# A change to a kernel

A Trainium2 kernel in raw Bass for eight cores. Each change is traced through the code before it is run; then its result is given, and at the end why.

## The inputs

From the reference program:

~~~python
D_MODEL = 1024
BATCH = 16
SEQ = 4096
DEPTH = 2
HEAD_DIM = 64
ATTN_WIDTH = D_MODEL // 2
N_Q_HEADS = ATTN_WIDTH // HEAD_DIM
N_KV_HEADS = max(N_Q_HEADS // 4, 1)
Q_PER_KV = N_Q_HEADS // N_KV_HEADS
KV_WIDTH = N_KV_HEADS * HEAD_DIM
WINDOW = 128
BLOCK = 128
CHUNK = 128
SGU_GROUP_DIM = 128
SGU_WIDTH = D_MODEL // 2
SGU_GROUPS = SGU_WIDTH // SGU_GROUP_DIM
ALPHA = (2.0 * DEPTH) ** 0.25
BETA = (8.0 * DEPTH) ** -0.25
LN_EPS = 1e-5
SPLITS = (ATTN_WIDTH, KV_WIDTH, KV_WIDTH, ATTN_WIDTH,
          SGU_WIDTH, SGU_WIDTH, SGU_WIDTH, D_MODEL, D_MODEL)
IN_COLS = sum(SPLITS)
kernel_name = "hybrid_swa_sink_sgu_gated_deepnorm"
def setup_inputs(seed: int = 0) -> dict:
    key = jax.random.key(seed)
    ks = jax.random.split(key, 16)
    L, D = DEPTH, D_MODEL
    x = jax.random.normal(ks[0], (BATCH, SEQ, D), jnp.float32)
    ln_in_g = 1.0 + 0.05 * jax.random.normal(ks[1], (D,), jnp.float32)
    ln_in_b = 0.02 * jax.random.normal(ks[2], (D,), jnp.float32)
    col_scale = jnp.concatenate([
        jnp.ones((ATTN_WIDTH + KV_WIDTH,), jnp.float32),
        jnp.full((KV_WIDTH,), BETA, jnp.float32),
        jnp.ones((ATTN_WIDTH,), jnp.float32),
        jnp.full((SGU_WIDTH,), BETA, jnp.float32),
        jnp.ones((2 * SGU_WIDTH + 2 * D,), jnp.float32)])
    w_in = jax.random.normal(ks[3], (L, D, IN_COLS), jnp.float32) * (D ** -0.5) * col_scale
    b_in = 0.02 * jax.random.normal(ks[4], (L, IN_COLS), jnp.float32)
    sinks = 0.5 * jax.random.normal(ks[5], (L, N_Q_HEADS), jnp.float32)
    vn_g = 1.0 + 0.05 * jax.random.normal(ks[6], (L, SGU_WIDTH), jnp.float32)
    vn_b = 0.02 * jax.random.normal(ks[7], (L, SGU_WIDTH), jnp.float32)
    w_s = jax.random.normal(ks[8], (L, SGU_GROUPS, CHUNK, CHUNK), jnp.float32) * (CHUNK ** -0.5)
    b_s = 1.0 + 0.1 * jax.random.normal(ks[9], (L, SGU_GROUPS, CHUNK), jnp.float32)
    p_a = jax.random.normal(ks[10], (L, ATTN_WIDTH, D), jnp.float32) * (ATTN_WIDTH ** -0.5) * BETA
    p_b = jax.random.normal(ks[11], (L, SGU_WIDTH, D), jnp.float32) * (SGU_WIDTH ** -0.5) * BETA
    w_out = jax.random.normal(ks[12], (L, D, D), jnp.float32) * (D ** -0.5) * BETA
    b_out = 0.02 * jax.random.normal(ks[13], (L, D), jnp.float32)
    ln_g = 1.0 + 0.05 * jax.random.normal(ks[14], (L, D), jnp.float32)
    ln_b = 0.02 * jax.random.normal(ks[15], (L, D), jnp.float32)
    return {"x": x, "ln_in_g": ln_in_g, "ln_in_b": ln_in_b, "w_in": w_in, "b_in": b_in,
            "sinks": sinks, "vn_g": vn_g, "vn_b": vn_b, "w_s": w_s, "b_s": b_s,
            "p_a": p_a, "p_b": p_b, "w_out": w_out, "b_out": b_out,
            "ln_g": ln_g, "ln_b": ln_b}
~~~

## The kernel

This version passes the check below. Parts that the changes do not touch are left out, as marked.

~~~python
import contextlib
import numpy as np
import concourse.bass as bass
import concourse.mybir as mybir
from concourse.bass_utils import run_bass_kernel_spmd
F32 = mybir.dt.float32
BF16 = mybir.dt.bfloat16
U16 = mybir.dt.uint16
AF = mybir.ActivationFunctionType
ALU = mybir.AluOpType
AX = mybir.AxisListType.X
D = 1024
ALPHA = 4.0 ** 0.25
# ... lines 14 to 16 left out
S_Q, S_KV, S_VB, S_U, S_GB, S_GA, S_RA, S_RB, S_PB, S_PA, S_WO = 0, 1, 2, 3, 4, 5, 6, 8, 10, 11, 12
# ... lines 18 to 20 left out
EARLY = 4
B_Q, B_K, B_U, B_GB, B_GA, B_R, N_BIAS = 0, 4, 5, 9, 13, 17, 33
class Event:
    def __init__(self, sem, per=1):
        self.sem, self.per = sem, per
    def __call__(self, s, i=0):
        return self.sem, self.per * s + i + 1
class Own:
    def __init__(self, sem):
        self.sem, self.n = sem, 0
    def up(self):
        self.n += 1
        return self.sem
# ... lines 34 to 36 left out
    def wait_ge(self, sem, n):
        if n > self.met.get(sem, 0):
            self.e.wait_ge(sem, n)
            self.met[sem] = n
class Banks:
    POOLS = {"A": (0, 1, 2), "S": (3, 4, 5), "G": (5, 6, 7), "W": (0, 1, 2, 3, 4), "X": (5,), "O": (6,), "T": (7,),
             "S2": (3, 4, 5, 7), "Q2": (0, 1, 2, 3, 4, 5, 7), "W2": (0, 1, 2, 3, 4, 5, 6, 7)}
    def __init__(self):
        self.n, self.taken, self.emptied, self.of, self.was = 0, [0] * 8, [None] * 8, {}, {}
    def take(self, pool, tile, emptied):
        b = min(self.POOLS[pool], key=lambda i: self.taken[i])
        self.n += 1
        before = self.was[tile] = self.emptied[b]
        self.taken[b], self.emptied[b], self.of[tile] = self.n, emptied, b
        return b, before
class Slabs:
    def __init__(self, stages):
        ns = len(stages)
        self.key, self.slot, self.first, self.at, self.fills, self.before, self.last_stage = [], [], [], {}, {}, [], []
# ... lines 56 to 63 left out
        for n, (s, k) in enumerate(seq):
# ... lines 65 to 67 left out
            seen.add(lk)
# ... lines 69 to 77 left out
        for i, count in enumerate((2, 1, 6)):
            for _ in range(count):
# ... lines 80 to 113 left out
    def retire(self, slot):
        self.retired.add(slot)
        if slot in self.free:
            self.free.remove(slot)
def build(n_tok, seq_len):
# ... lines 119 to 138 left out
    def sb(name, shape, dt=F32):
        return es.enter_context(nc.sbuf_tensor(name, list(shape), dt))
# ... lines 141 to 152 left out
    tRb = sb("tRb", [128, 8, 512], BF16)
# ... lines 154 to 162 left out
    gb = sb("gb", [128, 6, D])
# ... lines 164 to 179 left out
    mvi = [sb("mv_i%d" % i, [128, 4, 2]) for i in range(2)]
    smp, smv = sb("sm_p", [128, 3, 4]), sb("sm_v", [128, 3, 4])
    smi = [sb("sm_i%d" % i, [128, 3, 4]) for i in range(2)]
    ps = [es.enter_context(nc.psum_tensor("ps%d" % i, [128, 512], F32)) for i in range(8)]
    psX = ps[5][:].bitcast(BF16)
    psP = ps[7][:].bitcast(BF16)
    def flat(t):
        return t.rearrange("p a b -> p (a b)")
    slotv = [ring[:, i, :] for i in range(4)] + [
        flat(gb[:, 2:4, :]).bitcast(BF16), flat(gb[:, 4:6, :]).bitcast(BF16),
        PT[:].rearrange("p a b h k -> p (a b h k)"), flat(tRb[:]), flat(stg[:]).bitcast(BF16)]
# ... lines 191 to 194 left out
    def gT(i, kc):
        o = 2 * N_BIAS + i * 8 + kc
        return cs[:, o:o + 1]
    def vng(l, g):
        o = 2 * N_BIAS + 48 + l * 4 + g
        return cs[:, o:o + 1]
    stages = []
    for i in range(NT // 2):
        stages += [(2 * i, 0), (2 * i + 1, 0), (2 * i, 1), (2 * i + 1, 1)]
    NS = len(stages)
    slabs = Slabs(stages)
    banks = Banks()
    def sem(name):
        return es.enter_context(nc.semaphore(name))
    def event(name, per=1):
        return Event(sem(name), per)
    q_mm, k_mm, v_mm, vb_mm = event("q_mm", 4), event("k_mm"), event("v_mm"), event("vb_mm", 4)
    u_mm, gb_mm, ga_mm, r_mm = event("u_mm", 4), event("gb_mm", 4), event("ga_mm", 4), event("r_mm", 16)
    pb_mm, pa_mm, o_mm = event("pb_mm", 8), event("pa_mm", 8), event("o_mm", 8)
    t_mm, sg_mm, sc_mm = event("t_mm", 4), event("sg_mm", 4), event("sc_mm", 16)
# ... lines 215 to 221 stand in the diff
    vap_ev, vai_ev, vav_ev = event("vap_ev", 2), event("vai_ev", 2), event("vav_ev", 2)
    vn_ev, ug_ev, mix_ev, yb_ev = event("vn_ev", 4), event("ug_ev", 4), event("mix_ev", 4), event("yb_ev", 4)
    nm_ev, es_ev, rc_ev = event("nm_ev", 16), event("es_ev", 4), event("rc_ev", 4)
    pt_ev, pvx_ev, v_ev = event("pt_ev", 8), event("pvx_ev", 4), event("v_ev")
    pbx_ev, pax_ev, sum_ev = event("pbx_ev", 8), event("pax_ev", 8), event("sum_ev", 8)
    rh_ev, cc_ev, rb_ev, set_ev = event("rh_ev", 8), event("cc_ev", 2), event("rb_ev"), event("set_ev")
    fva_ev, fnb_ev, fz_ev = event("fva_ev"), event("fnb_ev"), event("fz_ev")
    vo = Own(sem("dve_own"))
    rsp_ev, rsi_ev, rsv_ev = event("rsp_ev", 2), event("rsi_ev", 2), event("rsv_ev", 2)
    pn_ev, kc_ev, lg_ev, lg0_ev = event("pn_ev", 8), event("kc_ev", 2), event("lg_ev", 4), event("lg0_ev", 4)
    msk_ev, frs_ev, fg_ev = event("msk_ev"), event("frs_ev"), event("fg_ev")
    po = Own(sem("pool_own"))
    d_ring, d_cast = [sem("d_ring%d" % i) for i in range(9)], [sem("d_cast%d" % i) for i in range(9)]
    d_keep = [sem("d_keep%d" % i) for i in range(9)]
    d_xr = [[sem("d_xr%d_%d" % (i, j)) for j in range(4)] for i in range(2)]
    d_y = [[sem("d_y%d_%d" % (i, j)) for j in range(4)] for i in range(2)]
    d_yf = [sem("d_yf%d" % i) for i in range(8)]
    d_stg = [sem("d_stg%d" % i) for i in range(2)]
    d_pk = [sem("d_pk%d" % i) for i in range(2)]
# ... lines 241 to 273 left out
    def mid_order(s):
        if s in PAIRS:
            return [("vb", s), ("u", s), ("vb", s + 1), ("u", s + 1), ("gb", s), ("gb", s + 1), ("ga", s), ("ga", s + 1)]
        return [] if s - 1 in PAIRS else [("vb", s), ("u", s), ("gb", s), ("ga", s)]
# ... lines 278 to 281 left out
    def late(s):
# ... lines 283 to 286 left out
        return ("vb", 2), ("vb", 3), ("u", 0), ("u", 2), ("gb", 0)
    def gain_at(s, here):
        out = []
        if s > 1:
            at = (("out", 0), ("out", 1), ("out", 2), ("out", 3))
            if s == 2:
                at = (("2vb", 0), ("2u", 0), ("2gb", 0), ("2ga", 0))
            if s == 3:
                at = (("out", 0), ("out", 2), ("pb", 1), ("q", 1))
            out += [(s - 2, j) for j in range(4) if at[j] == here]
        if s == NS - 1:
            at = (("gb", 0), ("gb", 2), ("ga", 0), ("ga", 2))
            out += [(s - 1, j) for j in range(4) if at[j] == here]
        return out
    def put_at(s, here):
        out = []
        if s > 3 and stages[s - 2][1] == 1:
            at = (("vb", 0), ("vb", 1), ("vb", 2), ("u", 0))
            out += [(s - 2, j) for j in range(4) if at[j] == here]
        if s == NS - 1:
            at = (("ga", 0), ("ga", 2), ("r", 0), ("r", 2))
            out += [(s - 1, j) for j in range(4) if at[j] == here]
        return out
    def brings_x(s):
        return s + 2 < NS and s > 0 and stages[s + 2][1] == 0
    def x_late(s):
# ... lines 313 to 320 stand in the diff
        pv = [j for j in range(4) if 4 * j + 8 + o == i]
        turn = [j for j in range(4) if 4 * j + 6 + o == i]
        norm = [j for j in range(4) if 4 * j + 3 == i]
        sc = [(j, c) for j in range(4) for c in range(4) if 4 * j - 1 + c == i]
        return pv, turn, norm, sc
    def p_turned(s, j):
        return d_pk[j % 2], 16 * (2 * (s - EARLY) + j // 2 + 1)
    def last_pv(s):
        return "q", 0 if s < EARLY else 1
    def residual_in(s, j):
        if stages[s][1] == 1:
            return lg_ev(s - 2, j)
        if s < 2:
            return lg0_ev(s, j)
        return rh_ev(stages[s][0] - 2, 2 * j + 1)
    def turn_at(s, here):
        if s in PAIRS:
            at = (("u", 1), ("u", 2), ("u", 3), ("u", 3)) if s == 0 else (("u", 0), ("u", 1), ("u", 2), ("u", 3))
        else:
            at = (("pb", 0), ("pb", 2), ("pb", 4), ("pb", 6))
        return [(s + 1, i) for i in range(4) if at[i] == here and s < NS - 1]
    def turned(s, j):
        return d_xt[j], 16 * (s - EARLY)
    def tensor(e):
        w = Waits(e)
        def wide(s, pool="W2"):
            return "W" if s < EARLY else pool
        def features(s, k, col, tile, mm, emptied, pool="W", wd=512):
            n = slabs.at[s, k]
            b, freed = banks.take(pool, tile, emptied)
            if freed:
                w.wait_ge(*freed)
            w.wait_ge(*landed(n))
            sl, xT = slab8(n, wd), xT2[s % 2]
            for kc in range(8):
                w.wait_ge(*x_ev(s, kc))
                i = e.matmul(ps[b][:], sl[:, kc, col * 128:(col + 1) * 128], xT[:, kc, :], start=kc == 0, stop=kc == 7)
            i.then_inc(mm.sem)
        def turn_x(s, kc2):
            b, freed = banks.take("X", ("t", s, kc2), x_ev(s, 2 * kc2 + 1))
            if freed:
                w.wait_ge(*freed)
            for h in range(2):
                kc = 2 * kc2 + h
                for j in range(4):
                    w.wait_ge(*xb_ev(s, j))
                    i = e.transpose(out=psX[:, h * 512 + j * 128:h * 512 + (j + 1) * 128],
                                    in_=xbf[:, j, kc * 128:(kc + 1) * 128], identity=ident[:])
            i.then_inc(t_mm.sem)
        def sgu_consts(l):
            b, freed = banks.take("T" if l == 0 else "O", ("cc", l), cc_ev(l, 1))
            if freed:
                w.wait_ge(*freed)
            w.wait_ge(msk_ev.sem, MSK_SGU1 if l else MSK_SGU0)
            w.wait_ge(d_scr[l], 48)
            for g in range(4):
                i = e.matmul(ps[b][:, g * 128:(g + 1) * 128], scr[l][:, 512 + g * 128:512 + (g + 1) * 128],
                             scr[l][:, g * 128:(g + 1) * 128], start=True, stop=True)
            i.then_inc(cc_mm.sem)
        def q_part(s):
            for c in range(4):
                features(s, S_Q, c, ("q", s, c), q_mm, q_ev(s, c), pool=wide(s, "Q2"))
                if s > 0:
                    extra(s - 1, ("q", c))
        def kv_part(s):
            features(s, S_KV, 0, ("k", s), k_mm, k_ev(s, 1), pool=wide(s), wd=256)
            n = slabs.at[s, S_KV]
            b, freed = banks.take(wide(s), ("v", s), v_ev(s))
            w.wait_ge(*freed)
            sl, xT = slab8(n, 256), xT2[s % 2]
            for j in range(4):
                for kc in range(8):
                    i = e.matmul(ps[b][:, j * 128:(j + 1) * 128], xT[:, kc, j * 128:(j + 1) * 128], sl[:, kc, 128:256],
                                 start=kc == 0, stop=kc == 7)
            i.then_inc(v_mm.sem)
        def out_part(s):
# ... lines 397 to 409 stand in the diff
            b, freed = banks.take(wide(s), ("vb", s, j), vb_ev(s, j))
            if freed:
                w.wait_ge(*freed)
            w.wait_ge(*landed(n))
            sl, xT = slab8(n), xT2[s % 2]
            if s < EARLY:
                w.wait_ge(set_ev.sem, SET_ALL)
                w.wait_ge(d_vbb, 32)
                e.matmul(ps[b][:], row0[:], vbb[l][:], start=True, stop=False)
            else:
                w.wait_ge(pre_ev.sem, 4 * (s - EARLY) + j + 1)
            for kc in range(8):
                w.wait_ge(*x_ev(s, kc))
                i = e.matmul(ps[b][:], xT[:, kc, j * 128:(j + 1) * 128], sl[:, kc, :], start=False, stop=kc == 7,
                             skip_group_check=s >= EARLY)
            i.then_inc(vb_mm.sem)
        def sgu(s, g):
            l = stages[s][1]
            b, freed = banks.take("G", ("sg", s, g), mix_ev(s, g))
            if freed:
                w.wait_ge(*freed)
            w.wait_ge(*cc_ev(l, 1))
            hat = tRa[:, 0:4, :] if second_of_pair(s) else vnh[:]
            for j in range(4):
                w.wait_ge(*vn_ev(s, j))
                i = e.matmul(ps[b][:, j * 128:(j + 1) * 128], hat[:, j, g * 128:(g + 1) * 128], wT_bf[l][:, g, :],
                             start=True, stop=True)
            i.then_inc(sg_mm.sem)
        def scores(s, j, c):
            l = stages[s][1]
            b, freed = banks.take("S" if s < EARLY else "S2", ("sc", s, j, c), p_ev(s, 8 * j + 2 * c + 1))
            if freed:
                w.wait_ge(*freed)
# ... lines 443 to 446 left out
            e.matmul(ps[b][:], qT[:, j, c, :], kpad[l][:, :, j * 128:(j + 2) * 128], start=True,
                     stop=True).then_inc(sc_mm.sem)
        def turn(s, j):
            b, freed = banks.take("T", ("tu", s, j), pt_ev(s, 2 * j + 1))
            if freed:
                w.wait_ge(*freed)
# ... lines 453 to 458 left out
        def pv(s, j):
            l = stages[s][1]
            b, freed = banks.take("O", ("pv", s, j), pvx_ev(s, j))
            if freed:
                w.wait_ge(*freed)
            w.wait_ge(*v_ev(s))
            first = 0 if s < EARLY else 1
            for n, kb in enumerate((first, 1 - first)):
                w.wait_ge(*pt_ev(s, 2 * j + n))
                for hk in range(2):
                    i = e.matmul(ps[b][64 * hk:64 * hk + 64, :], vbuf[l][:, j + kb, 64 * hk:64 * hk + 64],
# ... lines 470 to 472 left out
        def attn(s, i):
            pvs, turns, _, scs = attn_at(s, i)
            for j in pvs:
                pv(s, j)
            if s < EARLY:
# ... lines 478 to 481 left out
        def merge(s, k, m):
            n = slabs.at[s, k]
            mm, out, src = (pb_mm, pbx_ev, gbT2[s % 2]) if k == S_PB else (pa_mm, pax_ev, gaT2[s % 2])
            b, freed = banks.take("W" if k == S_PB else wide(s), (k, s, m), out(s, m))
            w.wait_ge(*freed)
            w.wait_ge(*landed(n))
            sl = slab4(n)
            for kc in range(4):
                if k == S_PB:
                    w.wait_ge(*yb_ev(s, kc))
                else:
                    w.wait_ge(*pvx_ev(s, 3))
                i = e.matmul(ps[b][:], sl[:, kc, m * 128:(m + 1) * 128], src[:, kc, :], start=kc == 0, stop=kc == 3)
            i.then_inc(mm.sem)
        def extra(s, here):
# ... lines 497 to 501 left out
            if s == 0 and here == ("2gb", 2):
# ... lines 503 to 511 left out
        for s in range(NS):
            if s > 0:
                out_part(s - 1)
            for part, m in mid_order(s):
                for c in range(4):
                    if part == "vb":
                        vb_tile(m, c)
                    if part == "u":
                        features(m, S_U, c, ("u", m, c), u_mm, u_ev(m, c), pool=wide(m))
                    if part == "gb":
                        features(m, S_GB, c, ("gb", m, c), gb_mm, gb_ev(m, c), pool=wide(m))
# ... lines 523 to 530 left out
            for m in range(8):
# ... lines 532 to 534 left out
                else:
                    if s < EARLY:
# ... lines 537 to 547 left out
    def scalar(e):
        w = Waits(e)
        def norm(out, src, sm, j):
            return e.activation(out=out, in_=src, func=AF.Identity, bias=sm[:, 2, j:j + 1], scale=sm[:, 1, j:j + 1])
        def x_apply(s, j):
            w.wait_ge(*nbi_ev(s, j // 2))
            w.wait_ge(*rsi_ev(s, j // 2))
            norm(xbf[:, j, :], xres[:, s, j, :], smi[s], j).then_inc(xb_ev.sem)
        def x_apply_late(s, j):
            t = stages[s][0]
            w.wait_ge(*nbi_ev(t, j // 2))
            w.wait_ge(*rsi_ev(t, j // 2))
            w.wait_ge(d_stg[j % 2], 16 * (2 * (t - 2) + j // 2 + 1))
            if s - 1 > EARLY:
                w.wait_ge(*turned(s - 1, j))
            norm(xbf[:, j, :], stg[:, j % 2, :], smi[t % 2], j).then_inc(xb_ev.sem)
        def to_bf(s, j):
            if stages[s][1] == 0:
                w.wait_ge(*nbp_ev(s, j // 2))
                w.wait_ge(*rsp_ev(s, j // 2))
                if s == 0:
                    w.wait_ge(*cc_ev(1, 1))
                if s + 1 > EARLY:
                    w.wait_ge(*turned(s + 1, j))
                norm(xbf[:, j, :], xres[:, s % 2, j, :], smp, j).then_inc(xb_ev.sem)
        def seed(s, j):
            tile = "vb", s, j
# ... lines 575 to 580 stand in the diff
            d = xres[:, s % 2, j, :]
            norm(d, d, smp, j).then_inc(sec_ev.sem)
        def x_out(s, kc2):
            gi, xT = 2 * stages[s][1], xT2[s % 2]
            w.wait_ge(*t_mm(s, kc2))
            for h in range(2):
                kc = 2 * kc2 + h
                e.activation(out=xT[:, kc, :], in_=psX[:, h * 512:(h + 1) * 512], func=AF.Identity,
                             bias=gT(gi + 1, kc), scale=gT(gi, kc)).then_inc(x_ev.sem)
        def x_gain(s, kc2):
            gi, xT = 2 * stages[s][1], xT2[s % 2]
            for j in range(4):
                w.wait_ge(*turned(s, j))
            for kc in (2 * kc2, 2 * kc2 + 1):
                e.activation(out=xT[:, kc, :], in_=xT[:, kc, :], func=AF.Identity, bias=gT(gi + 1, kc),
                             scale=gT(gi, kc)).then_inc(x_ev.sem)
        def q_part(s):
            l = stages[s][1]
            for c in range(4):
                w.wait_ge(*q_mm(s, c))
                e.activation(out=qT[:, :, c, :], in_=ps[banks.of["q", s, c]][:].rearrange("p (j q) -> p j q", j=4),
                             func=AF.Identity, bias=bfm(l, B_Q + c)).then_inc(q_ev.sem)
                if s > 0:
                    extra(s - 1, ("q", c))
        def kv_part(s):
# ... lines 606 to 609 left out
            b = banks.of["k", s]
            for hk in range(2):
                r = slice(64 * hk, 64 * hk + 64)
                e.activation(out=kpad[l][r, hk, 128:640], in_=ps[b][r, :], func=AF.Identity,
                             bias=cs[r, l * N_BIAS + B_K:l * N_BIAS + B_K + 1]).then_inc(k_ev.sem)
        def scores(s, j, c):
            q, b = j % 2, banks.of["sc", s, j, c]
            o = ps[b][:].rearrange("p (h b k) -> p h b k", h=2, b=2)
            w.wait_ge(*nm_ev(s, 4 * j + c))
            if s == 0:
                w.wait_ge(*rb_ev(0))
            if s >= EARLY and j > 1:
                w.wait_ge(*p_turned(s, j - 2))
            elif s > EARLY:
                w.wait_ge(*p_turned(s - 1, j + 2))
            for hk in range(2):
                i = 2 * c + hk
                e.activation(out=Pq[:, q, hk * 4 + c, :], in_=o[:, hk, 1, :], func=AF.Exp, scale=0.125,
                             bias=nmx[:, q, i:i + 1], accum_out=den[:, q, i:i + 1]).then_inc(p_ev.sem)
        def attn(s, i):
            _, _, norms, scs = attn_at(s, i)
# ... lines 631 to 635 left out
        def extra(s, here):
# ... lines 637 to 640 left out
            for s1, kc2 in turn_at(s, here):
                if s < EARLY:
# ... lines 643 to 650 left out
            if brings_x(s):
                for j in range(2):
                    if here == (("pa", 1), ("pa", 3))[j]:
                        x_apply_late(s + 2, j)
            if s < 2:
                for j in range(4):
                    if here == RES_APP[j]:
                        d = xres[:, s, j, :]
                        w.wait_ge(*xb_ev(s, j))
                        norm(d, d, smi[s], j).then_inc(app_ev.sem)
# ... lines 661 to 682 left out
        for s in range(NS):
            l = stages[s][1]
            if s >= EARLY:
# ... lines 686 to 691 left out
            for part, m in mid_order(s):
                for c in range(4):
                    b = banks.of[part, m, c]
                    if part == "vb":
# ... lines 696 to 698 left out
                        if m == 2:
                            w.wait_ge(*rb_ev(1))
                        e.activation(out=vbg[:, c, :], in_=ps[b][:], func=AF.Gelu_apprx_tanh).then_inc(vb_ev.sem)
                    if part == "u":
                        w.wait_ge(*u_mm(m, c))
                        out = uT[:, c, :]
                        if second_of_pair(m):
                            out = tRa[:, 4 + c, :]
                            w.wait_ge(*(cc_ev(0, 1) if m == 1 else sum_ev(m - 2, 7)))
                        elif m > 0:
                            w.wait_ge(*yb_ev(m - 1 if m > 4 else m - 2, 3))
                        e.activation(out=out, in_=ps[b][:], func=AF.Gelu_apprx_tanh, bias=bfm(l, B_U + c)).then_inc(u_ev.sem)
                    if part == "gb":
                        w.wait_ge(*gb_mm(m, c))
                        e.activation(out=gbT2[m % 2][:, c, :], in_=ps[b][:], func=AF.Silu,
                                     bias=bfm(l, B_GB + c)).then_inc(gb_ev.sem)
                    if part == "ga":
                        w.wait_ge(*ga_mm(m, c))
                        e.activation(out=gaT2[m % 2][:, c, :], in_=ps[b][:], func=AF.Silu,
                                     bias=bfm(l, B_GA + c)).then_inc(ga_ev.sem)
                    extra(s, place(s, part, m, c))
            attn(s, -1)
            for i in range(16):
                w.wait_ge(*r_mm(s, i))
                if s in PAIRS and i >= 4:
                    w.wait_ge(*yb_ev(s + 1, 3))
                if s == 0 and i == 8:
                    w.wait_ge(*kept(slabs.at[0, S_U]))
                e.activation(out=(tRa if i < 8 else tRb)[:, i % 8, :], in_=ps[banks.of["r", s, i]][:], func=AF.Tanh,
                             bias=halfb[:, l, i:i + 1], scale=0.5).then_inc(r_ev.sem)
                attn(s, i)
                extra(s, ("r", i))
            for m in range(8):
                extra(s, ("pb", m))
            if s + 1 < NS:
# ... lines 734 to 741 stand in the diff
            w.wait_ge(*fnb_ev(0, j))
            norm(d, d, smp, j).then_inc(fin_ev.sem)
        w.wait_ge(*fz_ev(0, 1))
        d = xres[:, s % 2, 3, 512:1024]
        r0 = stages[s][0] * 512 + 3 * 128
        e.dma_start(out=y_d[r0:r0 + 128, 512:1024], in_=d).then_inc(d_yf[7], 16)
    def vector(e):
        w = Waits(e)
        def stats(src, j):
            e.bn_stats(out=st[:, j, 0:6], in_=src[:, 0:512]).then_inc(vo.up())
            e.bn_stats(out=st[:, j, 6:12], in_=src[:, 512:1024]).then_inc(vo.up())
        def gather(mv, j, n=12):
            w.wait_ge(vo.sem, vo.n)
            e.bn_aggr(out=mv[:, j, :], in_=st[:, j, 0:n]).then_inc(vo.up())
        def variance(mv, sm, j0, eps, done):
            w.wait_ge(vo.sem, vo.n)
            e.tensor_scalar(out=sm[:, 0, j0:j0 + 2], in0=mv[:, j0:j0 + 2, 1], scalar1=eps, scalar2=None,
                            op0=ALU.add).then_inc(done.sem)
        def shift(mv, sm, j0, done):
            e.scalar_tensor_tensor(out=sm[:, 2, j0:j0 + 2], in0=mv[:, j0:j0 + 2, 0], scalar=-1.0, op0=ALU.mult,
                                   in1=sm[:, 1, j0:j0 + 2], op1=ALU.mult).then_inc(done.sem)
        def shift_out(s, j0):
            w.wait_ge(*rsp_ev(s, j0 // 2))
            if s > 0:
                w.wait_ge(*sec_ev(s - 1, j0 + 1))
            shift(mvp, smp, j0, nbp_ev)
        def x_stats(t, j0, x):
            for j in (j0, j0 + 1):
                stats(x[:, j, :], j)
                gather(mvi[t % 2], j)
            variance(mvi[t % 2], smi[t % 2], j0, EPS, vai_ev)
        def x_stats_late(t, j0):
            for j in (j0, j0 + 1):
                w.wait_ge(d_stg[j % 2], 16 * (2 * (t - 2) + j // 2 + 1))
                stats(stg[:, j % 2, :], j)
# ... lines 777 to 784 stand in the diff
            e.tensor_copy(out=flat(wT_bf[l][:]), in_=scr[l][:, 0:512]).then_inc(cc_ev.sem)
            w.wait_ge(*cc_mm(l))
            e.tensor_tensor(out=flat(Cc[l][:]), in0=ps[banks.of["cc", l]][:], in1=scr[l][:, 1024:1536],
                            op=ALU.add).then_inc(cc_ev.sem)
        def resid_bias(l):
            i = 2 * l + 1
            w.wait_ge(d_bo[l], 16)
            w.wait_ge(d_row[l], 32)
            e.scalar_tensor_tensor(out=gb[:, i, :], in0=bo[l], scalar=1.0 / ALPHA, op0=ALU.mult, in1=gb[:, i, :],
# ... lines 794 to 802 stand in the diff
                for h in range(2):
                    add_out(s, j, h)
                w.wait_ge(*z_ev(s, 2 * j + 1))
                stats(xres[:, s % 2, j, :], j)
                gather(mvp, j)
                if j % 2 == 1:
                    variance(mvp, smp, j - 1, 4.0 * EPS, vap_ev)
                extra(s + 1, ("out", j))
                if j == 2:
                    shift_out(s, 0)
        def hat(s, j0):
            w.wait_ge(*rsv_ev(s, j0 // 2))
            if s == 1:
                w.wait_ge(*cc_mm(0))
            to = tRa[:, 0:4, :] if second_of_pair(s) else vnh[:]
            for j in (j0, j0 + 1):
                e.tensor_scalar(out=to[:, j, :], in0=vbg[:, j, :], scalar1=mvv[:, j, 0:1], scalar2=smv[:, 1, j:j + 1],
                                op0=ALU.subtract, op1=ALU.mult).then_inc(vn_ev.sem)
        def gated(s, g):
            u = tRa[:, 4:8, :] if second_of_pair(s) else uT[:]
            w.wait_ge(*mix_ev(s, g))
            w.wait_ge(*ug_ev(s, g))
            e.tensor_tensor(out=gbT2[s % 2][:, g, :], in0=mixed[:, g % 2, :], in1=u[:, g, :],
                            op=ALU.mult).then_inc(yb_ev.sem)
        def scores(s, j, c):
            q = j % 2
            o = ps[banks.of["sc", s, j, c]][:].rearrange("p (h b k) -> p h b k", h=2, b=2)
# ... lines 830 to 834 left out
            e.copy_predicated(out=o[:, :, 1, :], mask=upper[:].bitcast(U16).rearrange("p (h k) -> p h k", h=2),
                              data=sel).then_inc(vo.up())
            w.wait_ge(vo.sem, vo.n)
            m = nmx[:, q, 2 * c:2 * c + 2]
            e.tensor_reduce(out=m, in_=o[:, :, 1, :], axis=AX, op=ALU.max, negate=True).then_inc(vo.up())
            w.wait_ge(vo.sem, vo.n)
            si = stages[s][1] * 8 + 2 * c
            e.scalar_tensor_tensor(out=m, in0=m, scalar=0.125, op0=ALU.mult, in1=nsink[:, si:si + 2],
                                   op1=ALU.min).then_inc(nm_ev.sem)
        def attn(s, i):
# ... lines 845 to 848 left out
            for j in turns:
                if s < EARLY:
# ... lines 851 to 853 left out
            for j in norms:
                q = j % 2
                w.wait_ge(*nm_ev(s, 4 * j + 3))
                e.tensor_tensor(out=esk[:, q, :], in0=nmx[:, q, :], in1=sink[:, l * 8:l * 8 + 8],
                                op=ALU.add).then_inc(es_ev.sem)
                w.wait_ge(*p_ev(s, 8 * j + 7))
                w.wait_ge(*ek_ev(s, j))
                e.tensor_tensor(out=den[:, q, :], in0=den[:, q, :], in1=esk[:, q, :], op=ALU.add).then_inc(vo.up())
                w.wait_ge(vo.sem, vo.n)
# ... lines 863 to 865 left out
        def mask(s, j):
# ... lines 867 to 870 left out
            for kb in range(2):
                e.tensor_tensor(out=PT[:, j % 2, kb, :, :], in0=psP.rearrange("p (h k) -> p h k", h=8),
                                in1=tri[:, kb, :].unsqueeze(1).to_broadcast([128, 8, 128]),
                                op=ALU.mult).then_inc(pt_ev.sem)
        def mask_turned(s, j):
            w.wait_ge(*p_turned(s, j))
            for n, kb in enumerate((1, 0)):
                if n == 1:
                    w.wait_ge(*pt_ev(s, 2 * j))
                e.tensor_tensor(out=PT[:, j % 2, kb, :, :], in0=PT[:, j % 2, 0, :, :],
                                in1=tri[:, kb, :].unsqueeze(1).to_broadcast([128, 8, 128]),
                                op=ALU.mult).then_inc(pt_ev.sem)
        def weigh(s, j):
# ... lines 884 to 886 left out
            e.tensor_tensor(out=ga, in0=ps[banks.of["pv", s, j]][:].rearrange("p (c q) -> p c q", c=4), in1=ga,
                            op=ALU.mult).then_inc(pvx_ev.sem)
        def merge_b(s, m):
            w.wait_ge(*pb_mm(s, m))
            w.wait_ge(*r_ev(s, 8 + m))
            e.scalar_tensor_tensor(out=tRb[:, m, :], in0=tRb[:, m, :], scalar=1.0, op0=ALU.add,
                                   in1=ps[banks.of[S_PB, s, m]][:], op1=ALU.mult).then_inc(pbx_ev.sem)
        def merge_a(s, m):
            w.wait_ge(*pa_mm(s, m))
            w.wait_ge(*r_ev(s, m))
            e.scalar_tensor_tensor(out=tRa[:, m, :], in0=tRa[:, m, :], scalar=1.0, op0=ALU.add,
                                   in1=ps[banks.of[S_PA, s, m]][:], op1=ALU.mult).then_inc(pax_ev.sem)
            w.wait_ge(*pax_ev(s, m))
            e.tensor_tensor(out=tRb[:, m, :], in0=tRa[:, m, :], in1=tRb[:, m, :], op=ALU.add).then_inc(sum_ev.sem)
        def kv_part(s):
            l = stages[s][1]
            w.wait_ge(*v_mm(s))
            w.wait_ge(d_vbc, 32)
            if carries(s):
                w.wait_ge(*kc_ev(carried[s], 1))
            e.tensor_tensor(out=vbuf[l][:, 1:5, :], in0=ps[banks.of["v", s]][:].rearrange("p (j d) -> p j d", j=4),
                            in1=vbc[l][:].unsqueeze(1).to_broadcast([128, 4, 128]), op=ALU.add).then_inc(v_ev.sem)
        def residual_half(s, i):
            t, j, c = stages[s][0], i // 2, slice(i % 2 * 512, (i % 2 + 1) * 512)
# ... lines 911 to 923 stand in the diff
                    if here == ("vb", j0 + 1):
                        for j in (j0, j0 + 1):
                            w.wait_ge(d_xr[1][j], 16)
                        x_stats(1, j0, xres[:, 1, :, :])
                        x_shift(1, j0)
                if here == ("u", 1):
                    sgu_consts(0)
                if here == ("2gb", 2):
                    sgu_consts(1)
                if here == ("2ga", 1):
                    resid_bias(0)
            if s == 1 and here == ("q", 2):
                resid_bias(1)
            x_at = x_late(s)
            if x_at:
                t = stages[s + 1][0]
                if here == x_at[0]:
                    x_stats_late(t, 2)
                if here == x_at[1]:
                    x_shift(t, 2)
            if brings_x(s):
# ... lines 945 to 947 left out
                if here == ("pa", 1):
                    x_shift(t, 0)
            if s > 1 and stages[s][1] == 0:
                for i in range(8):
                    if here == RES_HALF[i]:
# ... lines 953 to 959 left out
        for j0 in (0, 2):
            for j in (j0, j0 + 1):
                w.wait_ge(d_xr[0][j], 16)
            x_stats(0, j0, xres[:, 0, :, :])
            x_shift(0, j0)
        e.memset(row0[:], 0.0).then_inc(vo.up())
        w.wait_ge(vo.sem, vo.n)
# ... lines 967 to 974 left out
        e.tensor_scalar(out=nsink[:], in0=sink[:], scalar1=-1.0, scalar2=None, op0=ALU.mult)
        w.wait_ge(d_cs, 16)
        for l in range(2):
            e.tensor_scalar(out=halfb[:, l, :], in0=cs[:, l * N_BIAS + B_R:l * N_BIAS + B_R + 16], scalar1=0.5,
                            scalar2=None, op0=ALU.mult).then_inc(set_ev.sem)
        kv_part(0)
        for s in range(NS):
# ... lines 982 to 984 left out
            for part, m in mid_order(s):
                for c in range(4):
                    if part == "vb":
                        w.wait_ge(*vb_ev(m, c))
                        e.bn_stats(out=st[:, c, 0:6], in_=vbg[:, c, :]).then_inc(vo.up())
# ... lines 990 to 994 left out
                    if part == "gb":
                        u = tRa[:, 4 + c, :] if second_of_pair(m) else uT[:, c, :]
                        w.wait_ge(*gb_ev(m, c))
                        e.tensor_tensor(out=u, in0=u, in1=gbT2[m % 2][:, c, :], op=ALU.mult).then_inc(ug_ev.sem)
                    if part == "ga":
# ... lines 1000 to 1004 left out
                        e.scalar_tensor_tensor(
                            out=mixed[:, c % 2, :].rearrange("p (j t) -> p j t", j=4),
                            in0=ps[banks.of["sg", m, c]][:].rearrange("p (j t) -> p j t", j=4), scalar=vng(l, c),
                            op0=ALU.mult, in1=Cc[l][:, c, :].unsqueeze(1).to_broadcast([128, 4, 128]),
                            op1=ALU.add).then_inc(mix_ev.sem)
# ... lines 1010 to 1028 left out
            for m in range(8):
                merge_a(s, m)
                extra(s, ("pa", m))
# ... lines 1032 to 1034 left out
        buf = s % 2
        def half(j, h):
            return xres[:, buf, j, h * 512:(h + 1) * 512]
        def finish(j):
            w.wait_ge(*frs_ev(0, j))
            e.scalar_tensor_tensor(out=smp[:, 2, j:j + 1], in0=mvp[:, j, 0:1], scalar=-1.0, op0=ALU.mult,
                                   in1=smp[:, 1, j:j + 1], op1=ALU.mult).then_inc(fnb_ev.sem)
        def centre(j, h):
            e.scalar_tensor_tensor(out=half(j, h), in0=half(j, h), scalar=mvp[:, j, 0:1], op0=ALU.subtract,
                                   in1=gb[:, 4, h * 512:(h + 1) * 512], op1=ALU.mult).then_inc(vo.up())
        def scale(j, h):
            w.wait_ge(*frs_ev(0, j))
            e.scalar_tensor_tensor(out=half(j, h), in0=half(j, h), scalar=smp[:, 1, j:j + 1], op0=ALU.mult,
                                   in1=gb[:, 5, h * 512:(h + 1) * 512], op1=ALU.add).then_inc(fz_ev.sem)
        for j in range(4):
            for h in range(2):
                add_out(s, j, h)
                w.wait_ge(*z_ev(s, 2 * j + h))
                e.bn_stats(out=st[:, j, 6 * h:6 * h + 6], in_=half(j, h)).then_inc(vo.up())
            gather(mvp, j)
            w.wait_ge(vo.sem, vo.n)
            w.wait_ge(*sec_ev(s - 1, 3))
            e.tensor_scalar(out=smp[:, 0, j:j + 1], in0=mvp[:, j, 1:2], scalar1=4.0 * EPS, scalar2=None,
                            op0=ALU.add).then_inc(fva_ev.sem)
# ... lines 1059 to 1064 left out
        w.wait_ge(vo.sem, vo.n)
        scale(3, 0)
        scale(3, 1)
        centre(2, 1)
        w.wait_ge(vo.sem, vo.n)
        scale(2, 1)
    def gpsimd(e):
        w = Waits(e)
        def cast(point):
            for n in slabs.fills.get(point, ()):
                if not slabs.first[n]:
                    continue
                l, k = slabs.key[n]
                if n in (0, 3):
                    for j in range(4):
                        w.wait_ge(d_xr[n // 3][j], 16)
                was = slabs.before[n]
                if was is not None:
                    w.wait_ge(*worn(was))
                    if slabs.first[was]:
                        w.wait_ge(*kept(was))
                slot = slabs.slot[n]
                e.dma_start(out=slotv[slot][:, 0:width(k)], in_=wpk[l, k][:, 0:width(k)]).then_inc(d_cast[slot], 16)
        def rstd(sm, j0, done):
            e.tensor_tensor(out=sm[:, 1, j0:j0 + 2], in0=sm[:, 0, j0:j0 + 2], in1=neghalf[:],
                            op=ALU.pow).then_inc(done.sem)
        def x_rstd(t, j0):
            w.wait_ge(*vai_ev(t, j0 // 2))
            if t > 1:
                w.wait_ge(*xb_ev((t - 2) // 2 * 4 + t % 2, 3))
            rstd(smi[t % 2], j0, rsi_ev)
        def gain(buf, j, i, done):
# ... lines 1097 to 1105 stand in the diff
            e.affine_select(out=m, in_=m, pattern=[[0, 4], [1, 128]], compare_op=ALU.is_ge, fill=0.0, base=0,
                            channel_multiplier=-1).then_inc(msk_ev.sem)
        def extra(s, here):
            if s == 0:
                for j0 in (0, 2):
                    if here == ("vb", j0 + 1):
                        x_rstd(1, j0)
                if here == ("2gb", 0):
                    sgu_mask(1)
            for s1, j in gain_at(s, here):
# ... lines 1116 to 1123 stand in the diff
                x_rstd(stages[s + 1][0], 2)
            if brings_x(s) and here == ("q", 1):
                x_rstd(stages[s + 2][0], 0)
            if s < 2:
                for j in range(4):
# ... lines 1129 to 1135 stand in the diff
                q = j % 2
                w.wait_ge(*rc_ev(s, j))
                for hk in range(2):
                    p = Pq[:, q, hk * 4:hk * 4 + 4, :]
                    r = rcp[:, q, :].rearrange("p (c h) -> p h c", h=2)[:, hk, :]
                    e.tensor_tensor(out=p, in0=p, in1=r.unsqueeze(2).to_broadcast([128, 4, 128]),
                                    op=ALU.mult).then_inc(pn_ev.sem)
        def kv_part(s):
            if carries(s):
                l, b = stages[s][1], before(s)
                w.wait_ge(*sc_mm(b, 15))
                w.wait_ge(*k_ev(b, 1))
                e.tensor_copy(out=kpad[l][:, :, 0:128], in_=kpad[l][:, :, 512:640]).then_inc(kc_ev.sem)
                w.wait_ge(*pv_mm(b, 3))
                w.wait_ge(*v_ev(b))
                e.tensor_copy(out=vbuf[l][:, 0, :], in_=vbuf[l][:, 4, :]).then_inc(kc_ev.sem)
        w.wait_ge(set_ev.sem, SET_IDENT)
        e.affine_select(out=ident[:], in_=ident[:], pattern=[[1, 128]], compare_op=ALU.is_equal, fill=0.0, base=0,
                        channel_multiplier=-1).then_inc(msk_ev.sem)
# ... lines 1155 to 1162 left out
        up = upper[:].rearrange("p (a k) -> p a k", a=2)
        e.affine_select(out=up, in_=up, pattern=[[0, 2], [1, 128]], compare_op=ALU.is_gt, fill=0.0, base=0,
# ... lines 1165 to 1173 left out
        for s in range(NS):
# ... lines 1175 to 1183 left out
            for part, m in mid_order(s):
# ... lines 1185 to 1189 left out
                cast(({"vb": S_VB, "u": S_U, "gb": S_GB, "ga": S_GA}[part], m))
# ... lines 1191 to 1202 left out
            for m in range(8):
                extra(s, ("pa", m))
# ... lines 1205 to 1213 left out
        def last_gain(j, h):
# ... lines 1215 to 1217 left out
            e.tensor_tensor(out=d, in0=d, in1=gb[:, 4, c], op=ALU.mult).then_inc(po.up())
            w.wait_ge(po.sem, po.n)
            e.tensor_tensor(out=d, in0=d, in1=gb[:, 5, c], op=ALU.add).then_inc(fg_ev.sem)
# ... lines 1221 to 1229 left out
    def sync(e):
        w = Waits(e)
        stored = set()
        def keep(s, k):
            n = slabs.at[s, k]
            key = slabs.key[n]
            if slabs.first[n] and key not in stored:
                stored.add(key)
                w.wait_ge(*landed(n))
                e.dma_start(out=ws[key[0]][k][:, 0:width(k)], in_=slotv[slabs.slot[n]][:, 0:width(k)]).then_inc(d_keep[slabs.slot[n]], 16)
        def load(point):
            for n in slabs.fills.get(point, ()):
                if slabs.first[n]:
                    continue
                l, k = slabs.key[n]
                was = slabs.before[n]
                w.wait_ge(*kept(slabs.key.index((l, k))))
                w.wait_ge(*worn(was))
                if slabs.first[was]:
                    w.wait_ge(*kept(was))
# ... lines 1250 to 1259 left out
        def rows(i):
            e.dma_start(out=gb[:, i, :], in_=gbr[i].partition_broadcast(128)).then_inc(d_row[i // 2], 16)
# ... lines 1262 to 1277 left out
        def extra(s, here):
# ... lines 1279 to 1300 left out
            if brings_x(s):
# ... lines 1302 to 1305 left out
                if here == ("pa", 6):
                    x_in(t, 2)
                    x_in(t, 3)
            if s > 1 and stages[s][1] == 0:
                for j in range(4):
                    if here == RES_LOAD[j]:
# ... lines 1312 to 1321 left out
        def turn_x_at(s, here):
            if s < EARLY or s == NS - 1:
# ... lines 1324 to 1332 left out
        for s in range(NS):
# ... lines 1334 to 1339 left out
            for part, m in mid_order(s):
                k = {"vb": S_VB, "u": S_U, "gb": S_GB, "ga": S_GA}[part]
# ... lines 1342 to 1349 left out
            for i in range(16):
# ... lines 1351 to 1353 left out
                if i % 4 == 3:
                    load((S_RA + i // 4, s))
                    if s >= EARLY:
# ... lines 1357 to 1369 left out
            for m in range(8):
                extra(s, ("pa", m))
# ... lines 1372 to 1427 left out
def _run(x, p, n_cores=N_CORES):
    B, S, _ = x.shape
# ... lines 1430 to 1453 left out
~~~

## The check

Each version is built for the chip and then run in the instruction-level simulator with its race detector on. The run must end, and the outputs must be finite and agree with the reference within bounds. A version can fail by a data race, a semaphore race, a deadlock, NaN or inf, wrong values, a read of memory that it has not written, or a refusal by the build. The simulator fills memory that was never written with NaN and refuses most reads of bytes that still belong to an earlier tile. The race detector takes semaphore waits and drains, with what follows from them, as order. Queue order serves between TensorE's matmuls and transposes, except in the row-tile case below; on another engine it does not order a compute instruction's write after an earlier compute instruction's read, whatever the distance. It also counts as data races, when nothing orders them, two engines on one PSUM bank and 32-partition quadrant, reads included; two matmuls from different row tiles of one tiling mode into one bank and quadrant; and two Pool instructions in which different Q7 cores both read or both write the same 16 partitions, the cores being counted from each operand's start partition. A wait on an engine's compute instruction covers its earlier compute instructions. Most reads of SBUF or PSUM bytes last written under another tensor's name are refused, padding included.

## Change 1, to the kernel above

~~~diff
--- before.py
+++ after.py
@@ -215,7 +215,7 @@
     tu_mm, pv_mm, cc_mm = event("tu_mm", 4), event("pv_mm", 4), event("cc_mm")
     q_ev, k_ev, vb_ev, u_ev = event("q_ev", 4), event("k_ev", 2), event("vb_ev", 4), event("u_ev", 4)
     gb_ev, ga_ev, r_ev, x_ev = event("gb_ev", 4), event("ga_ev", 4), event("r_ev", 16), event("x_ev", 8)
-    pre_ev = event("pre_ev", 4)
+    pre_ev, os_ev, x2_ev = event("pre_ev", 4), event("os_ev", 8), event("x2_ev", 2)
     p_ev, ek_ev = event("p_ev", 32), event("ek_ev", 4)
     xb_ev, sec_ev, app_ev, fin_ev = event("xb_ev", 4), event("sec_ev", 4), event("app_ev", 4), event("fin_ev")
     z_ev, nbp_ev, nbi_ev = event("z_ev", 8), event("nbp_ev", 2), event("nbi_ev", 2)
@@ -313,8 +313,8 @@
         if not brings_x(s - 1):
             return None
         return (("r", 2), ("r", 6), ("r", 10)) if s == 3 else (("vb", 1), ("u", 2), ("u", 3))
-    RES_HALF = (("gb", 1), ("gb", 2), ("gb", 3), ("q", 0), ("q", 1), ("q", 2), ("q", 3), ("pa", 7))
-    RES_LOAD = (("u", 1), ("u", 2), ("u", 3), ("gb", 0))
+    RES_HALF = (("q", 0), ("q", 0), ("q", 1), ("q", 1), ("q", 2), ("q", 2), ("q", 3), ("q", 3))
+    RES_LOAD = (("u", 3), ("gb", 0), ("gb", 1), ("gb", 2))
     RES_APP = (("r", 15), ("pb", 1), ("pb", 3), ("pb", 5))
     def attn_at(s, i):
         o = 0 if s < EARLY else 1
@@ -397,13 +397,14 @@
             for j in range(4):
                 for h in range(2):
                     n = slabs.at[s, S_WO + h]
-                    b, freed = banks.take(wide(s), ("o", s, 2 * j + h), z_ev(s, 2 * j + h))
-                    w.wait_ge(*freed)
+                    b, _ = banks.take(wide(s), ("o", s, 2 * j + h), z_ev(s, 2 * j + h))
+                    w.wait_ge(*os_ev(s, 2 * j + h))
                     w.wait_ge(*landed(n))
                     sl = slab8(n)
                     for kc in range(8):
                         w.wait_ge(*sum_ev(s, kc))
-                        i = e.matmul(ps[b][:], tRb[:, kc, j * 128:(j + 1) * 128], sl[:, kc, :], start=kc == 0, stop=kc == 7)
+                        i = e.matmul(ps[b][:], tRb[:, kc, j * 128:(j + 1) * 128], sl[:, kc, :], start=False, stop=kc == 7,
+                                     skip_group_check=True)
                     i.then_inc(o_mm.sem)
         def vb_tile(s, j):
             n, l = slabs.at[s, S_VB], stages[s][1]
@@ -575,6 +576,12 @@
             w.wait_ge(*banks.was[tile])
             w.wait_ge(d_vbb, 32)
             e.activation(out=ps[banks.of[tile]][:], in_=vbb[stages[s][1]][:], func=AF.Identity).then_inc(pre_ev.sem)
+        def seed_out(s, i):
+            tile, l = ("o", s, i), stages[s][1]
+            w.wait_ge(*banks.was[tile])
+            w.wait_ge(*rb_ev(l))
+            e.activation(out=ps[banks.of[tile]][:], in_=gb[:, 2 * l + 1, i % 2 * 512:(i % 2 + 1) * 512],
+                         func=AF.Identity, scale=2.0 * ALPHA).then_inc(os_ev.sem)
         def in_place(s, j):
             w.wait_ge(*nbp_ev(s, j // 2))
             w.wait_ge(*rsp_ev(s, j // 2))
@@ -734,8 +741,12 @@
                 q_part(s + 1)
             for m in range(8):
                 extra(s, ("pa", m))
+            for i in range(5):
+                seed_out(s, i)
             if s + 1 < NS:
                 kv_part(s + 1)
+            for i in range(5, 8):
+                seed_out(s, i)
         s = NS - 1
         for i, (j, h) in enumerate(((0, 0), (0, 1), (1, 0), (1, 1), (2, 0))):
             d = xres[:, s % 2, j, h * 512:(h + 1) * 512]
@@ -777,8 +788,11 @@
                 gather(mvi[t % 2], j)
             variance(mvi[t % 2], smi[t % 2], j0, EPS, vai_ev)
         def x_shift(t, j0):
+            sm = smi[t % 2]
             w.wait_ge(*rsi_ev(t, j0 // 2))
-            shift(mvi[t % 2], smi[t % 2], j0, nbi_ev)
+            shift(mvi[t % 2], sm, j0, nbi_ev)
+            e.tensor_scalar(out=sm[:, 0, j0:j0 + 2], in0=sm[:, 1, j0:j0 + 2], scalar1=2.0 * ALPHA, scalar2=None,
+                            op0=ALU.mult).then_inc(x2_ev.sem)
         def sgu_consts(l):
             w.wait_ge(d_scr[l], 48)
             w.wait_ge(msk_ev.sem, MSK_SGU1 if l else MSK_SGU0)
@@ -794,9 +808,14 @@
                                    op1=ALU.add).then_inc(rb_ev.sem)
         def add_out(s, j, h):
             z = xres[:, s % 2, j, h * 512:(h + 1) * 512]
+            t, l = stages[s]
             w.wait_ge(*o_mm(s, 2 * j + h))
             w.wait_ge(*residual_in(s, j))
-            e.scalar_tensor_tensor(out=z, in0=z, scalar=2.0 * ALPHA, op0=ALU.mult, in1=ps[banks.of["o", s, 2 * j + h]][:],
+            by = 2.0 * ALPHA
+            if s > 1 and l == 0:
+                w.wait_ge(*x2_ev(t, j // 2))
+                by = smi[t % 2][:, 0, j:j + 1]
+            e.scalar_tensor_tensor(out=z, in0=z, scalar=by, op0=ALU.mult, in1=ps[banks.of["o", s, 2 * j + h]][:],
                                    op1=ALU.add).then_inc(z_ev.sem)
         def out_part(s):
             for j in range(4):
@@ -911,13 +930,9 @@
             buf = t % 2
             d = xres[:, buf, j, c]
             w.wait_ge(d_xr[buf][j], 16 * (t // 2 + 1))
-            w.wait_ge(*rsi_ev(t, j // 2))
             w.wait_ge(d_row[0], 32)
             e.scalar_tensor_tensor(out=d, in0=d, scalar=mvi[buf][:, j, 0:1], op0=ALU.subtract, in1=gb[:, 0, c],
-                                   op1=ALU.mult).then_inc(vo.up())
-            w.wait_ge(vo.sem, vo.n)
-            e.scalar_tensor_tensor(out=d, in0=d, scalar=smi[buf][:, 1, j:j + 1], op0=ALU.mult, in1=gb[:, 1, c],
-                                   op1=ALU.add).then_inc(rh_ev.sem)
+                                   op1=ALU.mult).then_inc(rh_ev.sem)
         def extra(s, here):
             if s == 0:
                 for j0 in (0, 2):
@@ -1097,9 +1112,12 @@
             for h in range(2):
                 c = slice(h * 512, (h + 1) * 512)
                 d = xres[:, buf, j, c]
+                if i < 4:
+                    e.tensor_tensor(out=d, in0=d, in1=gb[:, i, c], op=ALU.mult).then_inc(done.sem if h else po.up())
+                    continue
                 e.tensor_tensor(out=d, in0=d, in1=gb[:, i, c], op=ALU.mult).then_inc(po.up())
                 w.wait_ge(po.sem, po.n)
-                e.tensor_tensor(out=d, in0=d, in1=gb[:, i + 1, c], op=ALU.add).then_inc((done if h else po).sem if h else po.up())
+                e.tensor_tensor(out=d, in0=d, in1=gb[:, i + 1, c], op=ALU.add).then_inc(done.sem if h else po.up())
         def sgu_mask(l):
             w.wait_ge(d_scr[l], 48)
             m = scr[l][:, 0:512].rearrange("p (g t) -> p g t", g=4)
@@ -1116,8 +1134,8 @@
                 i = 2 * (stages[s1][1] + 1)
                 w.wait_ge(*sec_ev(s1, j))
                 w.wait_ge(d_row[i // 2], 32)
-                if i == 2:
-                    w.wait_ge(*rb_ev(1))
+                if here[0] == "out":
+                    w.wait_ge(*sum_ev(s - 1, 7))
                 gain(s1 % 2, j, i, lg_ev)
             x_at = x_late(s)
             if x_at and here == x_at[0]:
@@ -1129,7 +1147,6 @@
                     if here == RES_APP[j]:
                         w.wait_ge(*app_ev(s, j))
                         w.wait_ge(d_row[0], 32)
-                        w.wait_ge(*rb_ev(0))
                         gain(s, j, 0, lg0_ev)
         def attn(s, i):
             for j in attn_at(s, i)[2]:
~~~

### Trace

1. The hunks, in the diff's order.
 - Semaphores: `os_ev` (8 per stage) and `x2_ev` (2 per tile) are added.
 - `RES_HALF` and `RES_LOAD` move to other points.
 - Tensor `out_part`: the wait on `freed` becomes `os_ev(s, 2 * j + h)`, and the matmuls use `start=False`.
 - Scalar `seed_out(s, i)`: waits on `banks.was["o", s, i]` and `rb_ev(l)`, then writes the PSUM bank from `gb[:, 2*l+1]` with scale `2*ALPHA`.
 - Scalar loop: `seed_out` 0 to 4 before `kv_part(s + 1)`, 5 to 7 after it.
 - Vector `x_shift`: writes `sm[:, 0]` as `2*ALPHA*rstd`.
 - Vector `add_out`: may use that column as a pointer scalar.
 - Vector `residual_half`: one instruction in place of two, with the `rsi_ev` wait dropped.
 - Pool `gain`: the bias add is dropped for `i < 4`.
 - Pool `gain` callers: the `rb_ev` waits are dropped, and `sum_ev(s - 1, 7)` is waited for at the "out" points.

2. `x2_ev`. Column 0 of `sm` is read by Pool `rstd`, which increments `rsi_ev`. `x_shift` has `w.wait_ge(*rsi_ev(t, j0 // 2))` before the new write, so that read is finished. Column 1 is then ready as well. The shift writes column 2, so the new instruction does not depend on it. `x2_ev(t, j0 // 2)` indexes two per tile, matching `per=2` if tiles are shifted in order. Could `add_out` read column 0 after a later tile replaced it? The reuse by tile t+2 lies partly in omitted lines, so this stays open and carries no weight.

3. `add_out` pointer scalar. `smi[t % 2][:, 0, j:j + 1]` is a [128, 1] fp32 operand in SBUF. `in0` is in SBUF and `in1` is the only PSUM tensor, which is legal for VectorE.

4. Pool `gain`. For `i < 4` and h=0 the increment is `po.up()`; for h=1 it is `done.sem`. The conditional evaluates `po.up()` only for h=0, so the count is right. A wait on `done` covers the earlier h=0 instruction on the same engine. The dropped `rb_ev` waits guarded reads of `gb[:, 1]` and `gb[:, 3]`, which this path no longer makes.

5. `out_part` and `start=False`. Bits decide whether the seed survives. The Trainium skill's PSUM page states that ScalarE writes leave the bits alone, and that a matmul without `first_mm` overwrites where the bit is clear. Full-bank matmuls such as `features` or `merge` leave all 512 columns set. In `kv_part` the "v" tile starts four 128-column groups in one bank, each start clearing the whole bank, so it ends with only columns 384 to 511 set. An "o" tile that follows a "v" tile loses its seed in columns 0 to 383. Which "o" follows "v" depends on the bank order, taken next.

6. Banks at s=0. `wide(0)` and `wide(1)` give "W", banks 0 to 4. `merge` for pb and pa, `q_part(1)`, `kv_part(1)` and `out_part(0)` all take from "W". The other tiles that can fall near there use "X" (5), "O" (6), "T" (7) or "G" (5 to 7), so the five "W" banks rotate by least recent take. The tensor lines that place `q_part`, pa and `kv_part` in the stage tail are left out. The scalar order is printed: q(1), the pa extras, seeds 0 to 4, then `kv_part(1)`. Both possible tensor placements are tried below.

7. First placement: pa(0..7), k, v, o(0..7). Name the banks after pa7, oldest first, a to e.
 - k takes a, and `emptied` becomes `k_ev(1, 1)`.
 - v takes b, and `emptied` becomes `v_ev(1)`.
 - o0, o1, o2 take c, d, e, each waiting for a `pax_ev`.
 - o3 takes a, so `banks.was["o", 0, 3]` is `k_ev(1, 1)`.
 - o4 takes b, so its wait is `v_ev(1)`.

 `seed_out(0, 3)` then executes `w.wait_ge(*banks.was[tile])`, waiting for `k_ev(1, 1)`. The only writer of `k_ev` is scalar `kv_part`: `bias=cs[r, ...]).then_inc(k_ev.sem)`. On this same in-order queue `kv_part(1)` comes after `for i in range(5): seed_out(s, i)`. ScalarE waits for an increment that it would itself make later, and no other engine can supply it.

8. Second placement: k, v, pa(0..7), o(0..7). Does this escape?
 - k a, v b, pa0 c, pa1 d, pa2 e, pa3 a.
 - pa3's `freed` is `k_ev(1, 1)`, and `merge` waits for it.
 - pa4 b, pa5 c, pa6 d, pa7 e; then o0 takes a after pa3, with `was` equal to `pax_ev(0, 3)`.

 `seed_out(0, 0)` waits for `pax_ev(0, 3)`, which needs `pa_mm(0, 3)`, which needs `k_ev(1, 1)`, which needs scalar `kv_part(1)`, again behind the seeds. The cycle closes here too.

9. Other placements. With k and v part way through pa, k's bank is taken again five takes later, always by a later pa or by one of o0 to o4. A later pa leads to `pax_ev` 3 to 7, which seeds 0 to 4 wait for in full; an o leads to step 7. With kv before `q_part(1)`, q3 would land on k's bank and wait for `k_ev(1, 1)`. Scalar `q_part(1)` needs `q_mm` of q3 before reaching `kv_part`, so the passing version would already hang; that placement is excluded. Placing kv after `out_part(0)` is excluded by the printed loop top, where `out_part(s - 1)` runs straight into `mid_order`: scalar `kv_part(1)` precedes the stage-1 work, and scores need k.

10. Could the wait already be met? `Waits` skips only values the engine has waited for before. `k_ev(1, 1)` is 1 per stage, value s + i + 1 = 1 + 1 + 1 = 3 because `event("k_mm")` has per 1 but `k_ev` has per 2: the value is 2·1 + 1 + 1 = 4. After `kv_part(0)` the semaphore is 2. It stays at 2, below 4, when the seeds run.

11. Late stages, "W2" with eight banks, in the first placement: k follows pa0, v follows pa1, o0 to o5 follow pa2 to pa7, o6 follows k and o7 follows v. Seeds 0 to 4 do not wait for k there, so no hang arises, but o7 would lose its bias in columns 0 to 383 by step 5. It would be a wrong-value fault, met only after s=0.

12. Weighing. The early-stage cycle at s=0 is certain under each placement that the passing code allows, because the scalar queue order and the five-bank pool are both printed. It stops ScalarE, then TensorE at `os_ev(0, 3)` or at pa3, before any output exists. The bit fault of step 11 comes later and is conditional on the omitted tensor order. The forecast is a deadlock in the first stage's output seeding.

Verdict before the run: it deadlocks (chance of passing: 4 in 100).

### Result

The version deadlocked.

~~~text
DeadlockException: Deadlock detected!
simulate(): machine quiescent with 5 timeline(s) still parked — deadlock:
  Core 0: ACT waits for an instruction of its own.
  Core 0: ACT is stuck at I-21088 (EventSemaphore, just before kernel.py:583): k_ev (Sem118) is 2 and must be >= 4. ACT I-21094 (Activation, kernel.py:620) would add 1, but comes 6 instructions after this wait, on the same engine; 61 more instructions would add to it.
  Core 0: SP is stuck at I-39482 (EventSemaphore, just before kernel.py:1268): o_mm (Sem110) is 3 and must be >= 7. PE I-1021 (Matmult, kernel.py:406) would add 1, but comes 8 instructions after I-1013, where PE is stuck; 252 more instructions would add to it.
  Core 0: PL is stuck at I-37902 (EventSemaphore, just before kernel.py:1104): vap_ev (Sem137) is 0 and must be >= 1. DVE I-27422 (TensorScalarPtr, kernel.py:769) would add 1, but comes 8 instructions after I-27414, where DVE is stuck; 61 more instructions would add to it.
  Core 0: PE is stuck at I-1013 (EventSemaphore, just before kernel.py:406): os_ev (Sem126) is 3 and must be >= 4. ACT I-21089 (Activation, kernel.py:583) would add 1, but comes 1 instruction after I-21088, where ACT is stuck; 252 more instructions would add to it.
  Core 0: DVE is stuck at I-27414 (EventSemaphore, just before kernel.py:818): o_mm (Sem110) is 3 and must be >= 4. PE I-1021 (Matmult, kernel.py:406) would add 1, but comes 8 instructions after I-1013, where PE is stuck; 252 more instructions would add to it.
~~~

## Trying a fix

Step 7 found it: ACT, 3 seeds done, wants `k_ev` 4 from `kv_part(1)` behind it; PE wants `os_ev` 4. `kv_part` must precede the seeds, its place in the passing version. Step 5's cleared bits need a cure too: the "v" tile should start its bank once.

~~~diff
--- before.py
+++ after.py
@@ -392,5 +392,5 @@
                 for kc in range(8):
                     i = e.matmul(ps[b][:, j * 128:(j + 1) * 128], xT[:, kc, j * 128:(j + 1) * 128], sl[:, kc, 128:256],
-                                 start=kc == 0, stop=kc == 7)
+                                 start=j == 0 and kc == 0, stop=kc == 7, skip_group_check=j > 0)
             i.then_inc(v_mm.sem)
         def out_part(s):
@@ -742,9 +742,7 @@
             for m in range(8):
                 extra(s, ("pa", m))
-            for i in range(5):
-                seed_out(s, i)
             if s + 1 < NS:
                 kv_part(s + 1)
-            for i in range(5, 8):
+            for i in range(8):
                 seed_out(s, i)
         s = NS - 1
~~~

TensorE issues k and v before the "o" tiles, so `k_ev` rises before any seed waits; seeds 5 to 7 wait only for `z_ev` 0 to 2, which earlier seeds permit. One start clears the v bank; the other three column groups overwrite and set their bits, so a following seed survives. The risks are the group bookkeeping of the v tile and a race at the moved residual points, whose lines are partly left out; neither looks likely. Chance of passing: 77 in 100.

The patched version passed the check.

The run confirms that the moved `kv_part` clears the deadlock. It does not test the "v" hunk alone, and the patched version was not run on a chip. "`kv_part` must precede the seeds" is too strong: seeds 0 to 2 got past their waits in the failing run and could stay ahead there. The patch gives that order up. "seeds 5 to 7 wait only for `z_ev` 0 to 2" fits the five-bank order of step 7 but is false for the late stages: step 11 puts o6 and o7 on k's and v's banks, so seeds 6 and 7 wait there for `k_ev` and `v_ev`.

## Why change 1 failed

The rule is in the code and the message: a wait placed before its own increment on one in-order queue is never met. Before the change, `w.wait_ge(*freed)` stood on TensorE, leaving ScalarE free to run its `kv_part`.

A chip would hang too: the Trainium skill's tensor page makes ACT strict FIFO, and its hang page lists unsatisfiable waits (not run).

The trace in hindsight. The forecast was right, and step 7 decided it. The message settles the placement that steps 6 to 9 left open because of unprinted tensor lines; step 8's order would have stopped seed 0.

Step 10's "1 + 1 + 1 = 3" is false for `k_ev`; the same step ends at the right 4. Step 11's "met only after s=0" is false: step 7 itself puts o4 on v's bank at s=0, in the same bit state.

By step 5's rule that second fault stood in the failing version too. The patched version starts the v bank once, so the later column groups find their bits clear, overwrite and set them. Step 2's doubt rested on left-out lines; the passing run reported no race.

To carry over. When a bank's release wait moves to another engine, work out which tile held each bank before, and check that the new waiter does not come, in that engine's queue, ahead of the releasing instruction or of any instruction that the release depends on.
